# A change to a kernel

A Trainium2 kernel in raw Bass for eight cores. Each change is traced through the code before it is run; then its result is given, and at the end why.

## The inputs

From the reference program:

~~~python
D_MODEL = 1024
BATCH = 8
SEQ = 2048
DEPTH = 1
CHUNK = 64
HEAD_DIM = 64
D_FF = 2816
EPS = 1e-6
NEG_INF = -1e30
H_A = 8
KV_A = 2
G_A = H_A // KV_A
WINDOW_A = 128
BACK_A = WINDOW_A // CHUNK
H_B = 8
BACK_B = 8
REL_CLIP = 128
N_REL = 2 * REL_CLIP + 1
QA = H_A * HEAD_DIM
KVA = KV_A * HEAD_DIM
QB = H_B * HEAD_DIM
D_IN = QA + 2 * KVA + 3 * QB
SPLITS = (QA, QA + KVA, QA + 2 * KVA, QA + 2 * KVA + QB, QA + 2 * KVA + 2 * QB)
D_MIX = QA + QB
N_MOD = 9
kernel_name = "hybrid_chunk_causal_swa_sink_relbias_macaron"
def setup_inputs(seed: int = 0) -> dict:
    key = jax.random.key(seed)
    ks = jax.random.split(key, 32)
    f32 = jnp.float32
    def w(k, shape, fan_in, mult=1.0):
        return jax.random.normal(k, shape, f32) * (mult * fan_in ** -0.5)
    def gain(k, n):
        return 1.0 + 0.05 * jax.random.normal(k, (DEPTH, n), f32)
    def bias(k, n):
        return 0.02 * jax.random.normal(k, (DEPTH, n), f32)
    return {
        "x": jax.random.normal(ks[0], (BATCH, SEQ, D_MODEL), f32),
        "c": jax.random.normal(ks[1], (BATCH, D_MODEL), f32),
        "w_ada": w(ks[2], (DEPTH, D_MODEL, N_MOD * D_MODEL), D_MODEL, 0.3),
        "b_ada": bias(ks[3], N_MOD * D_MODEL),
        "g_pre_ffn1": gain(ks[4], D_MODEL),
        "w_gate1": w(ks[5], (DEPTH, D_MODEL, D_FF), D_MODEL),
        "w_up1": w(ks[6], (DEPTH, D_MODEL, D_FF), D_MODEL),
        "w_down1": w(ks[7], (DEPTH, D_FF, D_MODEL), D_FF),
        "g_post_ffn1": gain(ks[8], D_MODEL),
        "g_pre_mix": gain(ks[9], D_MODEL),
        "w_in": w(ks[10], (DEPTH, D_MODEL, D_IN), D_MODEL),
        "b_in": bias(ks[11], D_IN),
        "sinks_a": jax.random.normal(ks[12], (DEPTH, H_A), f32),
        "rel_bias_b": 0.5 * jax.random.normal(ks[13], (DEPTH, H_B, N_REL), f32),
        "g_grp_a": gain(ks[14], QA),
        "g_grp_b": gain(ks[15], QB),
        "w_out": w(ks[16], (DEPTH, D_MIX, D_MODEL), D_MIX),
        "b_out": bias(ks[17], D_MODEL),
        "g_post_mix": gain(ks[18], D_MODEL),
        "g_pre_ffn2": gain(ks[19], D_MODEL),
        "w_gate2": w(ks[20], (DEPTH, D_MODEL, D_FF), D_MODEL),
        "w_up2": w(ks[21], (DEPTH, D_MODEL, D_FF), D_MODEL),
        "w_down2": w(ks[22], (DEPTH, D_FF, D_MODEL), D_FF),
        "g_post_ffn2": gain(ks[23], D_MODEL),
    }
~~~

## The kernel

This version passes the check below. Parts that the changes do not touch are left out, as marked.

~~~python
import numpy as np
from contextlib import ExitStack
import concourse.bass as bass
import concourse.mybir as mybir
from concourse.bass_utils import run_bass_kernel_spmd
F32 = mybir.dt.float32
BF16 = mybir.dt.bfloat16
AF = mybir.ActivationFunctionType
ALU = mybir.AluOpType
D = 1024
SEQ = 2048
DFF = 2816
NJ = DFF // 128
TPH = 8
NSLOT = 3
NFIRST = 7
EPS = 1e-6
NEGM = -30000.0
ENGS = ('pe', 'act', 'dve', 'pool', 'sp')
class Sched:
    def __init__(self):
        self.ops = {e: [] for e in ENGS}
        self.cnt = {}
# ... lines 24 to 29 left out
        prev = self.reg_prev.setdefault(region, {})
# ... lines 31 to 40 left out
    def op(self, eng, fn, reads=(), writes=(), dma=None, regions=()):
# ... lines 42 to 68 left out
        self.cnt[key] = val
# ... lines 70 to 73 left out
        for r in reads:
            lst = self.readers.setdefault(r, [])
# ... lines 76 to 80 left out
        self.ops[eng].append((sorted(needs.items(), key=str), fn, key, inc))
        return ev
def _win_perm():
    QA0, KA0, VA0, QB0, KB0, VB0 = 0, 512, 640, 768, 1280, 1792
    idx = []
    for g in range(4):
        for kv in range(2):
            h = kv * 4 + g
            idx += list(range(QA0 + h * 64, QA0 + (h + 1) * 64))
# ... lines 90 to 114 stand in the diff
    nc = bass.Bass("TRN2", target_bir_lowering=False)
    def din(name, shape, dt=F32):
        return nc.dram_tensor(name, list(shape), dt, kind="ExternalInput")
    x_d = din("x", [SEQ, D]).ap()
    c_d = din("c", [8, 128]).ap()
    wada_d = din("w_ada", [18, 128, 8, 512]).ap()
    bada_d = din("b_ada", [72, 128]).ap()
    gpre_d = din("g_pre", [24, 128]).ap()
    gpost_d = din("g_post", [24, 128]).ap()
    wgu_d = [din("w_gu1", [11, 128, 8, 512]).ap(), din("w_gu2", [11, 128, 8, 512]).ap()]
    wd_d = [din("w_down1", [11, 128, 2, 1024]).ap(), din("w_down2", [11, 128, 2, 1024]).ap()]
    win_d = din("w_in", [4, 128, 8, 512]).ap()
    win4_d = din("w_in4", [128, 8, 256]).ap()
# ... lines 128 to 138 stand in the diff
    es = ExitStack()
    def sb(name, shape, dt):
        return es.enter_context(nc.sbuf_tensor(name, list(shape), dt))
    X = sb("X", [128, TPH, D], F32)
    HT = sb("HT", [128, 8, 1024], BF16)
    R1 = sb("R1", [128, 11264], F32)
    R2 = sb("R2", [128, 11264], F32)
    RING = sb("RING", [128, NSLOT, 8, 512], BF16)
    KAP = sb("KAP", [128, 512], BF16)
    KBP = sb("KBP", [128, 4, 512], BF16)
# ... lines 149 to 156 stand in the diff
    COLB = sb("COLB", [128, 69], F32)
    MODT = COLA[:, 0:72]
    GMOD = sb("GMOD", [128, 3, 8], F32)
    IDENT = sb("IDENT", [128, 128], F32)
    IDENTB = sb("IDENTB", [128, 128], BF16)
    YB = sb("YB", [128, 1024], BF16)
# ... lines 163 to 169 stand in the diff
    ONES = sb("ONES", [128, 128], BF16)
    PSALL = es.enter_context(nc.psum_tensor("psall", [128, 8, 512], F32))
    PS = [PSALL[:, i, :] for i in range(8)]
    PSB = PSALL[:].bitcast(BF16)
    GT = YB[0:8, 0:256].bitcast(F32)
# ... lines 175 to 178 left out
    XHB = XH[:].bitcast(BF16)
    R1b = R1[:].bitcast(BF16)
    R2b = R2[:].bitcast(BF16)
    RINGF = RING[:].bitcast(F32).rearrange("p s k c -> p s (k c)")
    SG1B = SG[:].bitcast(BF16)[:, 1, :]
    WOUT = R1b[:, 14336:22528].rearrange("p (i k c) -> p i k c", i=2, c=512)
    ADAB = [(R1b[:, 3072:7168], range(6, 14), 0), (R1b[:, 11264:15360], range(0, 8), 1),
            (R1b[:, 7168:11264], range(14, 22), 0), (R1b[:, 18432:22528], range(14, 22), 1)]
    ADAB = [(a.rearrange("p (k c) -> p k c", c=512), [("AT", j, tb) for j in js]) for a, js, tb in ADAB]
    AT = R1b.rearrange("p (b j t) -> p b j t", b=2, t=512)
    R1R = ("R1lo", "R1hi")
    WD = R2b.rearrange("p (j t) -> p j t", t=1024)
    QAT = R2b[:, 0:4096].rearrange("p (g t) -> p g t", t=1024)
    QBT = R2b[:, 4096:8192].rearrange("p (g t) -> p g t", t=1024)
    KBT = R2b[:, 8192:12288].rearrange("p (g t) -> p g t", t=1024)
# ... lines 194 to 203 stand in the diff
        c = stcol[0]
        if c + n > 128:
            c = 0
        stcol[0] = c + n
        return c
# ... lines 209 to 212 left out
    def ring_pump():
        while ring_state['issued'] < len(ring_items):
            i = ring_state['issued']
            slot = ring_slot[i]
# ... lines 217 to 219 left out
            dst, src = ring_items[i](slot)
# ... lines 221 to 251 left out
        def add(tag, item, slot=None):
            plan[tag] = len(ring_items)
            ring_items.append(item)
            if slot is None:
                slot = ring_state['cycle']
                ring_state['cycle'] = (slot + 1) % NSLOT
            ring_slot.append(slot)
        def ada(i, hh, slot=None):
# ... lines 260 to 281 left out
    def ps_key(i):
        return ("ps", i)
    def dma_sp(out, in_, writes, reads=(), ch=None, regions=()):
        S.op('sp', lambda e: e.dma_start(out=out, in_=in_), reads=reads, writes=writes,
             dma=ch, regions=regions)
    def x_load(t, r0, reads=()):
# ... lines 288 to 294 left out
        for n, (i, hh) in enumerate(((1, 0), (1, 1), (0, 0), (0, 1))):
# ... lines 296 to 298 left out
    def setup():
# ... lines 300 to 316 left out
        S.op('dve', lambda e: e.tensor_copy(out=IDENTB[:], in_=IDENT[:]), reads=[("ident",)], writes=[("identb",)])
# ... lines 318 to 321 left out
        S.op('dve', lambda e: e.memset(ONES[0:2, :], 1.0), writes=[("ones",)])
        S.op('dve', lambda e: e.memset(BHL[:], 0.0), writes=[("bhi",), ("blo",)])
        LO0 = R2[:].bitcast(BF16)[0:1, 8192:8192 + 1664]
        S.op('dve', lambda e: e.tensor_copy(out=BHL[0:1, :], in_=BROW0), reads=[("brow", 0)], writes=[("bhi",)],
             regions=("R2",))
# ... lines 327 to 344 stand in the diff
            ins = None
            for cc in range(4):
                for k in range(8):
                    ins = e.matmul(PS[bank][:, cc:cc + 1], lhsT=lhs[:, k, cc * 128:(cc + 1) * 128],
                                   rhs=SC[:, k:k + 1], start=(k == 0), stop=(k == 7))
            return ins
        S.op('pe', fn, reads=keys + [("sc",)], writes=[ps_key(bank)])
        c0 = i * 8 + hh * 4
        S.op('dve', lambda e: e.tensor_tensor(out=MODT[:, c0:c0 + 4], in0=PS[bank][:, 0:4],
                                              in1=COLA[:, c0:c0 + 4], op=ALU.add),
             reads=[ps_key(bank), ("cola",)], writes=[("modt", i, hh)])
    def ada_item(i, hh):
        idx = plans[0][("ada", i, hh)]
# ... lines 358 to 376 left out
    XBUF = [(XHB[:, 0, 0:1024], [("xh", 0)]), (XHB[:, 1, 0:1024], [("xh", 1)]),
            (YB[:], [("yb", 0), ("yb", 1)]), (SG1B, [("sg", 1)])]
    def rstd(c, c3, n=1):
        k0 = [("st", c + i) for i in range(n)]
# ... lines 381 to 394 left out
    def front_scale(src, keys, xb, c3):
        dst, dkeys = XBUF[xb]
        S.op('dve', lambda e: e.tensor_scalar(out=dst, in0=src, scalar1=ST[:, c3:c3 + 1], scalar2=None, op0=ALU.mult),
             reads=keys + [("st", c3)], writes=dkeys)
    def mod_evac(s, k, dst, psrc, pkey, wkeys, on_act):
        rd = [pkey, ("gmod", s), ("modt", 3 * s, 0), ("modt", 3 * s, 1)]
# ... lines 401 to 408 left out
    def back(s, t, xb, bank, split=True):
        src, skeys = XBUF[xb]
        where = lambda k: (bank + 1, (k - 4) * 128) if split and k >= 4 else (bank, k * 128)
        def fn(e):
            ins = None
            for k in range(8):
                bk, c0 = where(k)
                ins = e.transpose(out=PSB[:, bk, c0:c0 + 128], in_=src[:, k * 128:(k + 1) * 128],
                                  identity=IDENTB[:])
            return ins
# ... lines 419 to 427 left out
            def fn(e, t=t, src=src):
                ins = None
                for k in range(8):
                    ins = e.transpose(out=PSB[:, k // 2, (k % 2) * 512 + t * 128:(k % 2) * 512 + (t + 1) * 128],
                                      in_=src[:, k * 128:(k + 1) * 128], identity=IDENTB[:])
                return ins
# ... lines 434 to 477 left out
        last = {}
        for i, (g, jj, tb) in enumerate(order):
            last[g] = i
        for i, (g, jj, tb) in enumerate(order):
# ... lines 482 to 520 left out
                        def fn(e, t=t, hh=hh, bk=bk, g=g):
                            ins = None
                            for j in (2 * g, 2 * g + 1):
                                ins = e.matmul(PS[bk][:], lhsT=AT[:, t // 4, j, (t % 4) * 128:(t % 4 + 1) * 128],
                                               rhs=WD[:, j, hh * 512:(hh + 1) * 512], start=(j == 0), stop=(j == NJ - 1))
                            return ins
# ... lines 527 to 529 left out
                def fn(e, t=t, hh=hh, bk=bk):
                    ins = None
                    for j in range(NJ):
                        ins = e.matmul(PS[bk][:], lhsT=AT[:, t // 4, j, (t % 4) * 128:(t % 4 + 1) * 128],
                                       rhs=WD[:, j, hh * 512:(hh + 1) * 512], start=(j == 0), stop=(j == NJ - 1))
                    return ins
# ... lines 536 to 540 left out
    def mixer(hf):
# ... lines 542 to 548 left out
        def evac_T(dst, bank, bcol, wkey):
            i = ev_i[0]
            ev_i[0] += 1
            if i % 2 == 0:
                S.op('act', lambda e: e.activation(out=dst, in_=PS[bank][:], func=AF.Identity,
                                                   bias=COLB[:, bcol:bcol + 1], scale=1.0),
# ... lines 555 to 559 left out
        def proj_T(tag, g, dst3, gi, bcol, name, tb, bank):
            idx = plan[tag]
            slot = ring_slot[idx]
            def fn(e):
                ins = None
                for k in range(8):
                    ins = e.matmul(PS[bank][:], lhsT=RING[:, slot, k, g * 128:(g + 1) * 128],
                                   rhs=HT[:, k, tb * 512:(tb + 1) * 512], start=(k == 0), stop=(k == 7))
                return ins
            S.op('pe', fn, reads=ring_keys(idx) + [("HT", tb * 4 + tt, k) for tt in range(4) for k in range(8)],
                 writes=[ps_key(bank)])
            dst = dst3[:, gi, tb * 512:(tb + 1) * 512] if gi is not None else dst3[:, tb * 512:(tb + 1) * 512]
            evac_T(dst, bank, bcol, (name, gi, tb))
        def proj_V(tag, t, bank):
            idx = plan[tag]
            slot = ring_slot[idx]
            def fn(e):
                for k in range(8):
                    e.matmul(PS[bank][:], lhsT=HT[:, k, t * 128:(t + 1) * 128], rhs=RING[:, slot, k, 0:512],
                             start=(k == 0), stop=False)
                return e.matmul(PS[bank][:], lhsT=ONES[:, :], rhs=BHL[:, 0:512], start=False, stop=True)
# ... lines 581 to 585 left out
        def proj_VA(tag, t, bank):
            idx = plan[tag]
            slot = ring_slot[idx]
            def fn(e):
                for k in range(8):
                    e.matmul(PS[bank][:, 0:128], lhsT=HT[:, k, t * 128:(t + 1) * 128],
                             rhs=RING[:, slot, k, 128:256], start=(k == 0), stop=False)
                return e.matmul(PS[bank][:, 0:128], lhsT=ONES[:, :], rhs=BHL[:, 512:640], start=False, stop=True)
            S.op('pe', fn, reads=ring_keys(idx) + [("HT", t, k) for k in range(8)] + [("ones",), ("bhi",), ("blo",)],
                 writes=[ps_key(bank)])
            S.op('dve', lambda e: e.tensor_copy(out=VA[:, t, :].rearrange("p (h e) -> p h e", e=65)[:, :, 0:64],
                                                in_=PS[bank][:, 0:128].rearrange("p (h d) -> p h d", d=64)),
                 reads=[ps_key(bank)], writes=[("VA", t)], regions=("R2",))
        S.op('pool', lambda e: e.memset(VA.rearrange("p t (h e) -> p t h e", e=65)[:, :, :, 64:65], 1.0),
             writes=[("vaones",)], regions=("R2",))
        S.op('pool', lambda e: e.memset(VB.rearrange("p t (h e) -> p t h e", e=65)[:, :, :, 64:65], 1.0),
             writes=[("vbones",)], regions=("R2",))
        trio = ((("win", 0), QAT, 48, "QAT"), (("win", 1), QBT, 52, "QBT"), (("win", 2), KBT, 56, "KBT"))
        for t in range(4):
            proj_V(("win", 3, 0), t, t)
        ring_release(plan[("win", 3, 0)])
        if hf == 0:
            setup_tables_ops()
        proj_T(("win", 4, 0), 0, KAT, None, 60, "KAT", 0, 0)
# ... lines 610 to 614 left out
        for tag, dst3, b0, name in trio:
# ... lines 616 to 618 left out
        for hh in range(2):
# ... lines 620 to 625 left out
        def gu_chunk(g, jj, part):
            idx = plan[("gu", 1, g)]
            slot = ring_slot[idx]
            j = g * 2 + jj
            bank = nb()
            def fn(e):
                ins = None
                for k in range(8):
                    ins = e.matmul(PS[bank][:], lhsT=RING[:, slot, k, part * 256 + jj * 128:part * 256 + (jj + 1) * 128],
                                   rhs=HT[:, k, 0:512], start=(k == 0), stop=(k == 7))
                return ins
# ... lines 637 to 650 left out
        early = []
        for tag, dst3, b0, name in trio:
# ... lines 653 to 661 left out
        mid = [(lambda t=t: proj_V(("win", 3, 1), t, nb())) for t in range(5, TPH)]
        mid.append((lambda: ring_release(plan[("win", 3, 1)]), None))
        gus = [(lambda: S.phase("R1lo"), None)]
# ... lines 665 to 668 left out
        count = lambda lst: sum(1 for c in lst if not isinstance(c, tuple))
        def run_chunks(lst, n):
            done = 0
            while lst:
                if isinstance(lst[0], tuple):
                    lst.pop(0)[0]()
                    continue
                if done >= n:
                    return done
# ... lines 678 to 824 stand in the diff
            for grp in range(2):
                S.op('act', (lambda e, grp=grp: e.activation(out=JNK[:, 0:512], in_=XH[:, yb, grp * 512:(grp + 1) * 512],
                                                             func=AF.Square, scale=512.0 ** -0.5,
                                                             accum_out=ST[:, c3 + grp:c3 + grp + 1])),
                     reads=[("xh", yb)], writes=[("sg", 0), ("st", c3 + grp)])
            c5 = newst(2)
            rstd(c3, c5, 2)
            v["o"] = c5
        def o_scale(m, v):
            yb = m % 2
            c5 = v["o"]
            for grp in range(2):
                S.op('dve', (lambda e, grp=grp: e.tensor_scalar(out=YB[:, grp * 512:(grp + 1) * 512],
                                                                in0=XH[:, yb, grp * 512:(grp + 1) * 512],
                                                                scalar1=ST[:, c5 + grp:c5 + grp + 1], scalar2=None,
                                                                op0=ALU.mult)),
                     reads=[("xh", yb), ("st", c5 + grp)], writes=[("yb", grp)])
        def tail_a(m):
            bank = nb()
            def fn(e):
                ins = None
                for k in range(8):
                    ins = e.transpose(out=PSB[:, bank, k * 128:(k + 1) * 128],
                                      in_=YB[:, k * 128:(k + 1) * 128], identity=IDENTB[:])
                return ins
# ... lines 850 to 855 left out
        def tail_b(m):
            hold[0] = True
            for hh in range(2):
                def fn2(e, hh=hh):
                    for k in range(8):
                        e.matmul(PS[6 + hh][:], lhsT=HT[:, k, m * 128:(m + 1) * 128], rhs=WOUT[:, hh, k, :],
                                 start=(k == 0), stop=False)
                    return e.matmul(PS[6 + hh][:], lhsT=ONES[:, :], rhs=BHL[:, 640 + hh * 512:640 + (hh + 1) * 512],
                                    start=False, stop=True)
                S.op('pe', fn2, reads=[("wo", hh)] + [("HT", m, k) for k in range(8)] + [("ones",), ("bhi",), ("blo",)],
                     writes=[ps_key(6 + hh)], regions=("R1hi",))
        def back2(m):
# ... lines 868 to 874 stand in the diff
            def post():
                hold[0] = False
# ... lines 877 to 933 stand in the diff
        o = [(g, jj, 1) for g in range(NFIRST, NFIRST + 3) for jj in range(2)]
        o += [(10, jj, tb) for jj in range(2) for tb in range(2)]
        return o + [(g + 11, jj, 1) for g in range(NFIRST) for jj in range(2)]
    def save_kv():
        S.op('pool', lambda e: e.tensor_copy(out=KAP[:], in_=KAT[:, 512:1024]),
             reads=[("KAT", None, 1)], writes=[("kvp",)], regions=("R2",))
        S.op('pool', lambda e: e.tensor_copy(out=KBP[:], in_=KBT[:, :, 512:1024]),
             reads=[("KBT", j, 1) for j in range(4)], writes=[("kvp",)], regions=("R2",))
        S.op('pool', lambda e: e.tensor_copy(out=VAP[:], in_=VA[:, 4:8, :]),
             reads=[("VA", t) for t in range(4, 8)] + [("vaones",)], writes=[("kvp",)], regions=("R2",))
        S.op('pool', lambda e: e.tensor_copy(out=VBP[:], in_=VB[:, 4:8, :]),
             reads=[("VB", t) for t in range(4, 8)] + [("vbones",)], writes=[("kvp",)], regions=("R2",))
# ... lines 946 to 998 left out
    for n, (i, hh) in enumerate(((1, 0), (1, 1), (0, 0), (0, 1))):
# ... lines 1000 to 1006 left out
    for hf in range(2):
# ... lines 1008 to 1018 left out
    sem_keys = sorted(S.cnt.keys(), key=str)
    sems = {}
    for i, k in enumerate(sem_keys):
        sems[k] = es.enter_context(nc.semaphore(f"s{i}"))
    def run_engine(e, name):
        for needs, fn, key, inc in S.ops[name]:
            for k, v in needs:
                e.wait_ge(sems[k], v)
            ins = fn(e)
            ins.then_inc(sems[key], inc)
        if name == 'sp':
            for k in sem_keys:
                e.wait_ge(sems[k], S.cnt[k])
    with nc.Block() as block:
# ... lines 1033 to 1039 left out
        def _(e):
            run_engine(e, 'dve')
        @block.gpsimd
        def _(e):
            run_engine(e, 'pool')
        @block.sync
# ... lines 1046 to 1052 stand in the diff
    f = lambda a: np.ascontiguousarray(np.asarray(a, dtype=np.float32))
    perm = _win_perm()
    w_in = f(inp["w_in"])[0][:, perm]
# ... lines 1056 to 1074 stand in the diff
        return np.ascontiguousarray(np.concatenate([cols(f(inp[a])[0], 256), cols(f(inp[b])[0], 256)], axis=3))
    def down(a):
        return np.ascontiguousarray(f(inp[a])[0].reshape(11, 2, 128, 1024).transpose(0, 2, 1, 3))
    shared = {
        "w_ada": cols(f(inp["w_ada"])[0], 512), "b_ada": f(inp["b_ada"])[0].reshape(72, 128),
        "g_pre": np.ascontiguousarray(g_pre), "g_post": np.ascontiguousarray(g_post),
# ... lines 1081 to 1090 stand in the diff
    in_maps = []
    for b in range(8):
        m = dict(shared)
        m["x"] = np.ascontiguousarray(x[b])
        m["c"] = np.ascontiguousarray(c[b].reshape(8, 128))
        in_maps.append(m)
# ... lines 1097 to 1105 left out
~~~

## The check

Each version is built for the chip and then run in the instruction-level simulator with its race detector on. The run must end, and the outputs must be finite and agree with the reference within bounds. A version can fail by a data race, a semaphore race, a deadlock, NaN or inf, wrong values, a read of memory that it has not written, or a refusal by the build. The simulator fills memory that was never written with NaN and refuses most reads of bytes that still belong to an earlier tile.

## Change 1, to the kernel above

~~~diff
--- before.py
+++ after.py
@@ -90,25 +90,26 @@
     idx += list(range(QB0, QB0 + 512)) + list(range(KB0, KB0 + 512)) + list(range(VB0, VB0 + 512))
     idx += list(range(KA0, KA0 + 128)) + list(range(VA0, VA0 + 128))
     return np.array(idx, dtype=np.int64)
-AORDER = [0, 4, 1, 5, 2, 6, 3, 7]
+HORDER = [0, 1, 2, 3, 4, 5, 6, 7]
 def _const_tables():
-    q = np.arange(128)[:, None]
-    s = np.arange(128)[None, :]
+    s = np.arange(128)[:, None]
+    q = np.arange(128)[None, :]
     qc = (q >= 64).astype(np.int64)
     sc = (s >= 64).astype(np.int64)
     slopes = np.array([2.0 ** (-8.0 * (i + 1) / 8) for i in range(8)], dtype=np.float64)
-    biasA = np.zeros((128, 8, 2, 128), dtype=np.float32)
+    biasA = np.zeros((128, 2, 8, 128), dtype=np.float32)
     for ko, koff in enumerate((-1, 0)):
         dist = np.abs(q - s - koff * 128).astype(np.float64)
         dchunk = qc - (2 * koff + sc)
         valid = (dchunk >= 0) & (dchunk <= 2)
-        for u, h in enumerate(AORDER):
-            biasA[:, u, ko, :] = np.where(valid, -slopes[h] * dist, NEGM).astype(np.float32)
-    maskB = np.zeros((128, 5, 128), dtype=np.float32)
-    for ko, koff in enumerate((-4, -3, -2, -1, 0)):
+        for h in range(8):
+            b = -slopes[h] * dist
+            biasA[:, ko, h, :] = np.where(valid, b, NEGM).astype(np.float32)
+    maskB = np.zeros((128, 4, 128), dtype=np.float32)
+    for ty, koff in enumerate((0, -1, -2, -4)):
         dchunk = qc - (2 * koff + sc)
         valid = (dchunk >= 0) & (dchunk <= 8)
-        maskB[:, ko, :] = np.where(valid, 0.0, NEGM).astype(np.float32)
+        maskB[:, ty, :] = np.where(valid, 0.0, NEGM).astype(np.float32)
     ident = np.eye(128, dtype=np.float32)
     return biasA * 8.0, maskB * 8.0, ident
 def build_nc(stage=3, dbg=False):
@@ -128,11 +129,11 @@
     bqk_d = din("b_qk", [13, 128]).ap()
     brow_d = din("b_row", [1, 1664]).ap()
     sinks_d = din("sinks", [1, 8]).ap()
-    rbT_d = din("rbT", [128, 5120]).ap()
+    rbT_d = din("rbT", [128, 4096]).ap()
     ggrp_d = din("g_grp", [8, 128]).ap()
     wout_d = din("w_out", [2, 128, 8, 512]).ap()
     biasA_d = din("biasA", [128, 2048]).ap()
-    maskB_d = din("maskB", [128, 640]).ap()
+    maskB_d = din("maskB", [128, 512]).ap()
     ident_d = din("ident", [128, 128]).ap()
     out_d = nc.dram_tensor("out", [SEQ, D], F32, kind="ExternalOutput").ap()
     ggd = nc.dram_tensor("gg_rows", [3, 8, 128], F32, kind="Internal").ap()
@@ -149,8 +150,9 @@
     VAP = sb("VAP", [128, 4, 130], BF16)
     VBP = sb("VBP", [128, 4, 520], BF16)
     GG = sb("GG", [128, 1024], F32)
-    EA = sb("EA", [128, 8, 256], BF16)
-    EB = sb("EB", [128, 8, 640], BF16)
+    EA = sb("EA", [128, 2, 8, 128], BF16)
+    EB = sb("EB", [128, 4, 8, 128], BF16)
+    QPX = sb("QPX", [128, 1024], BF16)
     XH = sb("XH", [128, 2, 1024], F32)
     SG = sb("SG", [128, 2, 512], F32)
     COLA = sb("COLA", [128, 80], F32)
@@ -163,7 +165,8 @@
     GC = sb("GC", [128, 8], F32)
     SC = sb("SC", [128, 8], BF16)
     NHALF = sb("NHALF", [128, 2], F32)
-    SINKN = sb("SINKN", [128, 8], F32)
+    EXPS = sb("EXPS", [128, 8], F32)
+    HALF = sb("HALF", [128, 2], F32)
     SINK = sb("SINK", [128, 8], F32)
     ST = sb("ST", [128, 128], F32)
     BHL = sb("BHL", [128, 1664], BF16)
@@ -194,10 +197,12 @@
     KAT = R2b[:, 12288:13312]
     VA = R2b[:, 13312:14352].rearrange("p (t e) -> p t e", e=130)
     VB = R2b[:, 14352:18512].rearrange("p (t e) -> p t e", e=520)
-    PB = [R2b[:, 18512 + i * 896:18512 + (i + 1) * 896] for i in range(4)]
-    PTB = [R1b[:, 11264 + i * 1024:11264 + i * 1024 + 896] for i in range(3)]
-    SCRF = R1[:, 0:5120]
-    SCRM = R1[:, 5632:6272]
+    NPT = 6
+    PT = [R1b[:, 11264 + i * 512:11264 + (i + 1) * 512] for i in range(NPT)]
+    QAP = [R2b[:, 18512 + i * 1024:18512 + (i + 1) * 1024].rearrange("p (a g q) -> p a g q", a=2, g=4) for i in range(2)]
+    QBP = [v.rearrange("p (h q) -> p h q", q=128) for v in (R2b[:, 20560:21584], QPX[:])]
+    SCRF = R1[:, 0:4096]
+    SCRM = R1[:, 4096:4608]
     S = Sched()
     stcol = [0]
     def newst(n=1):
@@ -327,18 +332,23 @@
         S.op('dve', lambda e: e.tensor_tensor(out=LO0, in0=BROW0, in1=BHL[0:1, :], op=ALU.subtract),
              reads=[("brow", 0), ("bhi",)], writes=[("lo0",)], regions=("R2",))
         dma_sp(BHL[1:2, :], LO0, [("blo",)], reads=[("lo0",)], ch=("c", 19), regions=("R2",))
-        S.op('dve', lambda e: e.tensor_scalar(out=SINKN[:], in0=SINK[:], scalar1=-1.0, scalar2=None, op0=ALU.mult),
-             reads=[("sink",)], writes=[("sinkn",)])
+        S.op('act', lambda e: e.activation(out=EXPS[:], in_=SINK[:], func=AF.Exp),
+             reads=[("sink",)], writes=[("exps",)])
+        S.op('dve', lambda e: e.memset(HALF[:], 0.0), writes=[("half",)])
+        S.op('dve', lambda e: e.memset(HALF[0:64, 0:1], 1.0), writes=[("half",)])
+        S.op('dve', lambda e: e.memset(HALF[64:128, 1:2], 1.0), writes=[("half",)])
     def setup_tables():
-        S.op('pool', lambda e: e.dma_start(out=EA[:].rearrange("p h k -> p (h k)"), in_=biasA_d), writes=[("ea",)],
+        S.op('pool', lambda e: e.dma_start(out=EA[:].rearrange("p a h q -> p (a h q)"), in_=biasA_d), writes=[("ea",)],
              dma=("c", 9))
-        dma_sp(SCRM, maskB_d, [("scrm",)] + [("ptb", i) for i in range(3)], ch=("c", 10), regions=("R1hi",))
+        dma_sp(SCRM, maskB_d, [("scrm",)], ch=("c", 10), regions=("R1lo",))
         dma_sp(SCRF, rbT_d, [("scrf",)], ch=("c", 11), regions=("R1lo",))
     def setup_tables_ops():
-        S.op('dve', lambda e: e.scalar_tensor_tensor(
-            out=EB[:], in0=SCRF.rearrange("p (h k) -> p h k", k=640), scalar=8.0,
-            in1=SCRM.unsqueeze(1).broadcast_to([128, 8, 640]), op0=ALU.mult, op1=ALU.add),
-            reads=[("scrm",), ("scrf",)] + [("ptb", i) for i in range(3)], writes=[("eb",)], regions=R1R)
+        for ty in range(4):
+            S.op('dve', (lambda e, ty=ty: e.scalar_tensor_tensor(
+                out=EB[:, ty, :, :], in0=SCRF[:, ty * 1024:(ty + 1) * 1024].rearrange("p (h q) -> p h q", q=128), scalar=8.0,
+                in1=SCRM[:, ty * 128:(ty + 1) * 128].unsqueeze(1).broadcast_to([128, 8, 128]),
+                op0=ALU.mult, op1=ALU.add)),
+                reads=[("scrm",), ("scrf",)], writes=[("eb",)], regions=("R1lo",))
     def ada_mm(lhs, keys, i, hh):
         bank = 7
         def fn(e):
@@ -678,147 +688,113 @@
                 lst.pop(0)()
                 done += 1
             return done
-        NU = TPH * 8
-        TLAG = 2
-        st = {}
-        def widths(m):
+        units = []
+        for m in range(TPH):
             M = hf * TPH + m
-            return min(M + 1, 5), min(M + 1, 2)
-        def kv_runs(m, n):
-            lo = m - n + 1
-            runs = []
-            if lo < 0:
-                runs.append((True, 4 + lo, -lo))
-            a = max(lo, 0)
-            runs.append((False, a, m - a + 1))
-            return runs
-        def kv_keys(m, n, name, groups):
-            lo = m - n + 1
-            keys = [("kvp",)] if lo < 0 else []
-            for mk in range(max(lo, 0), m + 1):
-                keys += [(name, g, mk // 4) for g in groups]
-            return keys
+            koA = [ko for ko in (-1, 0) if M + ko >= 0]
+            koB = [ko for ko in (-4, -3, -2, -1, 0) if M + ko >= 0]
+            lst = [("A", kv, ko) for kv in range(2) for ko in koA] + [("B", quad, ko) for ko in koB for quad in range(2)]
+            for x, (kind, a, ko) in enumerate(lst):
+                units.append((m, kind, a, ko, x, len(lst)))
+        NU = len(units)
+        SBANKS = (0, 1, 5)
+        tyB = {0: 0, -1: 1, -2: 2, -3: 2, -4: 3}
+        def kv_src(m, koff):
+            mk = m + koff
+            if mk >= 0:
+                ka = KAT[:, mk * 128:(mk + 1) * 128]
+                kb = lambda j: KBT[:, j, mk * 128:(mk + 1) * 128]
+                kk = [("KAT", None, mk // 4)], [("KBT", j, mk // 4) for j in range(4)], [("VA", mk), ("vaones",)], [("VB", mk), ("vbones",)]
+                return ka, kb, VA[:, mk, :], VB[:, mk, :], kk
+            pk = 4 + mk
+            ka = KAP[:, pk * 128:(pk + 1) * 128]
+            kb = lambda j: KBP[:, j, pk * 128:(pk + 1) * 128]
+            return ka, kb, VAP[:, pk, :], VBP[:, pk, :], ([("kvp",)],) * 4
+        def pads(m):
+            qb_ = m % 2
+            tl = slice(m * 128, (m + 1) * 128)
+            qbv = QBP[qb_].rearrange("p (j r) q -> p j r q", r=2)
+            for r in range(2):
+                S.op('pool', (lambda e, r=r: e.tensor_scalar(out=QAP[qb_][:, r, :, :], in0=QAT[:, :, tl],
+                                                             scalar1=HALF[:, r:r + 1], scalar2=None, op0=ALU.mult)),
+                     reads=[("half",)] + [("QAT", g, m // 4) for g in range(4)], writes=[("qap", qb_)], regions=("R2",))
+                S.op('pool', (lambda e, r=r: e.tensor_scalar(out=qbv[:, :, r, :], in0=QBT[:, :, tl],
+                                                             scalar1=HALF[:, r:r + 1], scalar2=None, op0=ALU.mult)),
+                     reads=[("half",)] + [("QBT", g, m // 4) for g in range(4)], writes=[("qbp", qb_)], regions=("R2",))
         def s_unit(u):
-            m, i = u // 8, u % 8
-            slot = u % 2
-            b0 = 2 * slot
-            nB, nA = widths(m)
-            flat = PSALL[:, b0:b0 + 2, :].rearrange("p b c -> p (b c)")
-            r = slice((i % 2) * 64, (i % 2) * 64 + 64)
-            j = i // 2
-            tl = slice(m * 128, (m + 1) * 128)
+            m, kind, a, ko, x, n = units[u]
+            ka, kb, va, vb, kk = kv_src(m, ko)
+            qb_ = m % 2
+            sb_ = SBANKS[u % 3]
+            pi = u % NPT
+            if kind == "A":
+                def fn(e):
+                    e.matmul(PS[sb_][:], lhsT=IDENTB[:], rhs=EA[:, ko + 1, a * 4:(a + 1) * 4, :].rearrange("p h q -> p (h q)"),
+                             start=True, stop=False)
+                    return e.matmul(PS[sb_][:], lhsT=ka, rhs=QAP[qb_][:, a, :, :].rearrange("p g q -> p (g q)"),
+                                    start=False, stop=True)
+                rd = kk[0] + [("qap", qb_), ("ea",), ("identb",)]
+            else:
+                def fn(e):
+                    ins = e.matmul(PS[sb_][:], lhsT=IDENTB[:],
+                                   rhs=EB[:, tyB[ko], a * 4:(a + 1) * 4, :].rearrange("p h q -> p (h q)"),
+                                   start=True, stop=False)
+                    for jj in range(2):
+                        j = a * 2 + jj
+                        ins = e.matmul(PS[sb_][:, jj * 256:(jj + 1) * 256], lhsT=kb(j),
+                                       rhs=QBP[qb_][:, 2 * j:2 * j + 2, :].rearrange("p h q -> p (h q)"),
+                                       start=False, stop=(jj == 1))
+                    return ins
+                rd = kk[1] + [("qbp", qb_), ("eb",), ("identb",)]
+            S.op('pe', fn, reads=rd, writes=[ps_key(sb_)], regions=("R2",))
+            S.op('act', lambda e: e.activation(out=PT[pi], in_=PS[sb_][:], func=AF.Exp, scale=0.125),
+                 reads=[ps_key(sb_)], writes=[("pt", pi)], regions=("R1hi",))
+            if x == n // 2 and m + 1 < TPH and m != 3:
+                pads(m + 1)
+        started = set()
+        def oslot(i, m):
+            bank = 2 + i // 7
+            first = (m, bank) not in started
+            started.add((m, bank))
+            return bank, (i % 7) * 65, first
+        def pv_unit(u):
+            m, kind, a, ko, x, n = units[u]
+            ka, kb, va, vb, kk = kv_src(m, ko)
+            pi = u % NPT
+            slots = [oslot((8 if kind == "B" else 0) + 4 * a + i, m) for i in range(4)]
             def fn(e):
                 ins = None
-                col = 0
-                for prev, t0, n in kv_runs(m, nB):
-                    src = KBP if prev else KBT
-                    k0 = t0 * 128
-                    left = n * 128
-                    while left:
-                        w = min(left, 512 - col % 512)
-                        ins = e.matmul(flat[:, col:col + w], lhsT=QBT[r, j, tl], rhs=src[r, j, k0:k0 + w],
-                                       start=True, stop=True, skip_group_check=True)
-                        col += w
-                        k0 += w
-                        left -= w
-                col = 640
-                for prev, t0, n in kv_runs(m, nA):
-                    src = KAP if prev else KAT
-                    ins = e.matmul(flat[:, col:col + n * 128], lhsT=QAT[r, j, tl], rhs=src[r, t0 * 128:(t0 + n) * 128],
-                                   start=True, stop=True, skip_group_check=True)
-                    col += n * 128
+                for i in range(4):
+                    bk, c, st_ = slots[i]
+                    rhs = va[:, a * 65:(a + 1) * 65] if kind == "A" else vb[:, (4 * a + i) * 65:(4 * a + i + 1) * 65]
+                    ins = e.matmul(PS[bk][:, c:c + 65], lhsT=PT[pi][:, i * 128:(i + 1) * 128], rhs=rhs, start=st_,
+                                   stop=False, skip_group_check=True)
                 return ins
-            S.op('pe', fn, reads=[("QBT", j, m // 4), ("QAT", j, m // 4)] + kv_keys(m, nB, "KBT", [j]) +
-                 kv_keys(m, nA, "KAT", [None]), writes=[ps_key(b0), ps_key(b0 + 1)], regions=("R2",))
-            if i == 0:
-                st[m] = (newst(8), newst(8), newst(8))
-            cA, cB, cE = st[m]
-            wB, wA = nB * 128, nA * 128
-            pk = [ps_key(b0), ps_key(b0 + 1)]
-            S.op('dve', lambda e: e.tensor_tensor_reduce(
-                out=flat[:, 0:wB], in0=flat[:, 0:wB], in1=EB[:, i, 640 - wB:640], scale=-0.125, scalar=3.0e38,
-                op0=ALU.add, op1=ALU.min, accum_out=ST[:, cB + i:cB + i + 1]),
-                reads=pk + [("eb",)], writes=pk + [("st", cB + i)])
-            S.op('dve', lambda e: e.tensor_tensor_reduce(
-                out=flat[:, 640:640 + wA], in0=flat[:, 640:640 + wA], in1=EA[:, i, 256 - wA:256], scale=-0.125,
-                scalar=SINKN[:, i:i + 1], op0=ALU.add, op1=ALU.min, accum_out=ST[:, cA + i:cA + i + 1]),
-                reads=pk + [("ea",), ("sinkn",)], writes=pk + [("st", cA + i)])
-            pb = u % 4
-            S.op('act', lambda e: e.activation(out=PB[pb][:, 0:wB], in_=flat[:, 0:wB], func=AF.Exp, scale=-1.0,
-                                               bias=ST[:, cB + i:cB + i + 1]),
-                 reads=pk + [("st", cB + i)], writes=[("pb", pb)], regions=("R2",))
-            S.op('act', lambda e: e.activation(out=PB[pb][:, wB:wB + wA], in_=flat[:, 640:640 + wA], func=AF.Exp, scale=-1.0,
-                                               bias=ST[:, cA + i:cA + i + 1]),
-                 reads=pk + [("st", cA + i)], writes=[("pb", pb)], regions=("R2",))
-        OG = ((0, 3), (3, 6), (6, 8))
-        def t_unit(u):
-            m, i = u // 8, u % 8
-            nB, nA = widths(m)
-            pb = u % 4
-            pt = u % 3
-            def fn(e):
-                ins = None
-                for b in range(nB + nA):
-                    ins = e.transpose(out=PSB[:, 4, b * 128:(b + 1) * 128], in_=PB[pb][:, b * 128:(b + 1) * 128],
-                                      identity=IDENTB[:])
-                return ins
-            S.op('pe', fn, reads=[("pb", pb), ("identb",)], writes=[ps_key(4)], regions=("R2",))
-            w = (nB + nA) * 128
-            if m < 4 and i in (2, 6):
-                S.op('dve', lambda e: e.tensor_copy(out=PTB[pt][:, 0:w], in_=PSB[:, 4, 0:w]),
-                     reads=[ps_key(4)], writes=[("ptb", pt)], regions=("R1hi",))
-            else:
-                S.op('act', lambda e: e.copy(out=PTB[pt][:, 0:w], in_=PSB[:, 4, 0:w]),
-                     reads=[ps_key(4)], writes=[("ptb", pt)], regions=("R1hi",))
-            a, b = [x for x in OG if x[0] <= i < x[1]][0]
-            if i == b - 1:
-                cA, cB, cE = st[m]
-                S.op('dve', lambda e: e.tensor_tensor(out=ST[:, cE + a:cE + b], in0=SINK[:, a:b], in1=ST[:, cA + a:cA + b],
-                                                      op=ALU.add),
-                     reads=[("sink",)] + [("st", cA + x) for x in range(a, b)], writes=[("st", cE + x) for x in range(a, b)])
-                S.op('act', lambda e: e.activation(out=ST[:, cE + a:cE + b], in_=ST[:, cE + a:cE + b], func=AF.Exp),
-                     reads=[("st", cE + x) for x in range(a, b)], writes=[("st", cE + x) for x in range(a, b)])
-        def pv_unit(u):
-            m, i = u // 8, u % 8
-            nB, nA = widths(m)
-            pt = u % 3
-            a, b = [x for x in OG if x[0] <= i < x[1]][0]
-            def fn(e):
-                ins = None
-                first = i == a
-                for part, n, v, vp, hh, blk0 in ((0, nA, VA, VAP, i % 2, nB), (1, nB, VB, VBP, i, 0)):
-                    c0 = ((i - a) * 2 + part) * 65
-                    blk = blk0
-                    for prev, t0, cnt in kv_runs(m, n):
-                        for t in range(t0, t0 + cnt):
-                            src = vp if prev else v
-                            ins = e.matmul(PS[5][:, c0:c0 + 65], lhsT=PTB[pt][:, blk * 128:(blk + 1) * 128],
-                                           rhs=src[:, t, hh * 65:(hh + 1) * 65], start=first, stop=False,
-                                           skip_group_check=True)
-                            first = False
-                            blk += 1
-                return ins
-            vk = []
-            for name, n, on in (("VA", nA, "vaones"), ("VB", nB, "vbones")):
-                lo = m - n + 1
-                vk += [(on,)] + ([("kvp",)] if lo < 0 else []) + [(name, t) for t in range(max(lo, 0), m + 1)]
-            S.op('pe', fn, reads=[("ptb", pt)] + vk, writes=[ps_key(5)], regions=("R1hi", "R2"))
-            if i != b - 1:
-                return
+            S.op('pe', fn, reads=[("pt", pi)] + kk[2 if kind == "A" else 3], writes=[ps_key(b) for b in sorted(set(s_[0] for s_ in slots))],
+                 regions=("R1hi", "R2"))
+            return x == n - 1
+        def finalize(m):
             yb = m % 2
-            n = b - a
-            cA, cB, cE = st[m]
-            ov = PS[5][:, 0:n * 130].rearrange("p (u a e) -> p u a e", a=2, e=65)
-            c2 = newst(6)
-            zk = [("st", c2 + x) for x in range(2 * n)]
-            S.op('dve', lambda e: e.tensor_tensor(out=ov[:, :, 0, 64], in0=ov[:, :, 0, 64], in1=ST[:, cE + a:cE + b], op=ALU.add),
-                 reads=[ps_key(5)] + [("st", cE + x) for x in range(a, b)], writes=[ps_key(5)])
-            zv = ST[:, c2:c2 + 2 * n].rearrange("p (u a) -> p u a", a=2)
-            S.op('dve', lambda e: e.reciprocal(out=zv, in_=ov[:, :, :, 64]), reads=[ps_key(5)], writes=zk)
-            dst = XH[:, yb, :].rearrange("p (a u e) -> p u a e", a=2, e=64)[:, a:b, :, :]
-            S.op('dve', lambda e: e.tensor_tensor(out=dst, in0=ov[:, :, :, 0:64],
-                                                  in1=zv.unsqueeze(3).broadcast_to([128, n, 2, 64]), op=ALU.mult),
-                 reads=[ps_key(5)] + zk, writes=[("xh", yb)])
+            c = newst(16)
+            stk = lambda c0, n: [("st", c0 + i) for i in range(n)]
+            packs = ((2, 0, 7), (3, 7, 7), (4, 14, 2))
+            for bk_, i0, nh in packs:
+                ov = PS[bk_][:, 0:nh * 65].rearrange("p (h e) -> p h e", e=65)
+                S.op('dve', (lambda e, ov=ov, i0=i0, nh=nh: e.tensor_copy(
+                    out=ST[:, c + i0:c + i0 + nh], in_=ov[:, :, 64:65].rearrange("p h e -> p (h e)"))),
+                    reads=[ps_key(bk_)], writes=stk(c + i0, nh))
+            S.op('dve', lambda e: e.tensor_tensor(out=ST[:, c:c + 8], in0=ST[:, c:c + 8], in1=EXPS[:, 0:8], op=ALU.add),
+                 reads=stk(c, 8) + [("exps",)], writes=stk(c, 8))
+            c2 = newst(16)
+            S.op('dve', lambda e: e.reciprocal(out=ST[:, c2:c2 + 16], in_=ST[:, c:c + 16]),
+                 reads=stk(c, 16), writes=stk(c2, 16))
+            for bk_, i0, nh in packs:
+                ov = PS[bk_][:, 0:nh * 65].rearrange("p (h e) -> p h e", e=65)
+                dst = XH[:, yb, i0 * 64:(i0 + nh) * 64].rearrange("p (h d) -> p h d", d=64)
+                S.op('dve', (lambda e, ov=ov, dst=dst, i0=i0, nh=nh: e.tensor_tensor(
+                    out=dst, in0=ov[:, :, 0:64],
+                    in1=ST[:, c2 + i0:c2 + i0 + nh].unsqueeze(2).broadcast_to([128, nh, 64]), op=ALU.mult)),
+                    reads=[ps_key(bk_)] + stk(c2 + i0, nh), writes=[("xh", yb)])
         def o_norm(m, v):
             yb = m % 2
             c3 = newst(2)
@@ -868,7 +844,9 @@
             gb[0] = 1
             back(2, m, m % 2, 6)
         timers = []
-        def chain(m, u):
+        hold = [False]
+        vt = [0.0]
+        def chain(m):
             v = {}
             def sq():
                 v["p"] = post_square(6, 7)
@@ -877,57 +855,97 @@
                 post_add(m, 6, 7, False, hf, v["p"])
             def fsq():
                 v["f"] = front_square(X[:, m, :], [("X", m)])
-            for n, fn in ((1, lambda: o_norm(m, v)), (2, lambda: o_scale(m, v)), (3, lambda: tail_a(m)), (4, lambda: tail_b(m)),
-                          (5, sq), (6, post), (7, fsq), (8, lambda: front_scale(X[:, m, :], [("X", m)], m % 2, v["f"])),
-                          (9, lambda: back2(m))):
-                timers.append((u + n, fn))
-        u = 0
+            at = vt[0]
+            for dt, cost, fn in ((2.5, 0, lambda: o_norm(m, v)), (2.5, 0, lambda: o_scale(m, v)), (1.0, 0.6, lambda: tail_a(m)),
+                                 (1.8, 3.9, lambda: tail_b(m)), (4.5, 0, sq), (2.5, 0, post), (3.0, 0, fsq),
+                                 (2.5, 0, lambda: front_scale(X[:, m, :], [("X", m)], m % 2, v["f"])),
+                                 (1.2, 0.6, lambda: back2(m))):
+                at += dt
+                timers.append((at, len(timers), cost, fn, m))
+            ready[m] = at
+        def run_due(force=None):
+            while True:
+                due = [t for t in timers if t[0] <= vt[0] or (force is not None and t[4] <= force)]
+                if not due:
+                    return
+                t = min(due)
+                timers.remove(t)
+                t[3]()
+                vt[0] += t[2]
+        def chunk(lst):
+            if hold[0]:
+                return 0
+            n = run_chunks(lst, 1)
+            vt[0] += 1.72 * n
+            return n
+        ready = {}
+        pend = []
+        first = {}
+        for x, un in enumerate(units):
+            first.setdefault(un[0], x)
         n1 = count(early)
         n2 = count(mid)
-        emitted = 0
-        gu0 = None
-        hold = [False]
-        gdone = [0]
-        while u <= NU + TLAG or timers:
-            if u == 32:
-                assert not early
-            if u == 40:
-                assert not mid
+        ngu = 4 * NFIRST
+        done = [0, 0, 0]
+        boost = [0]
+        wd_done = [False]
+        pads(0)
+        u = 0
+        gstart = None
+        while u < NU or pend or timers:
+            m = units[u][0] if u < NU else TPH
             if u < NU:
+                if m == 4 and u == first[4]:
+                    while early:
+                        if not chunk(early):
+                            vt[0] += 1.0
+                        run_due()
+                    pads(4)
+                if m == 5 and u == first[5]:
+                    while mid:
+                        if not chunk(mid):
+                            vt[0] += 1.0
+                        run_due()
                 s_unit(u)
-            due = sorted(x for x in range(len(timers)) if timers[x][0] <= u)
-            fns = [timers[x][1] for x in due]
-            timers[:] = [t for x, t in enumerate(timers) if x not in due]
-            if hold[0]:
-                pass
-            elif u < 32:
-                emitted += run_chunks(early, min(n1, (u + 1) * n1 // 31) - emitted)
-            elif u < 40:
-                run_chunks(mid, 1 if u % 2 else 0)
-            elif gu0 is not None:
-                want = 28 * min(u + 1 - gu0, NU - gu0) // (NU - gu0) + max(0, u + 1 - NU)
-                gdone[0] += run_chunks(gus, want - gdone[0])
-            if u == 30:
-                run_chunks(early, n1)
-            if u == 38:
-                run_chunks(mid, n2)
-            if TLAG <= u < NU + TLAG:
-                t_unit(u - TLAG)
-            if TLAG < u <= NU + TLAG:
-                pv_unit(u - TLAG - 1)
-                if (u - TLAG) % 8 == 0:
-                    chain((u - TLAG) // 8 - 1, u)
-            for fn in fns:
-                fn()
-            if u == 41 and hf == 0:
-                save_kv()
-            if u == 32 + TLAG + 9:
-                gu0 = u + 1
-            if u == NU + TLAG:
+                pend.append(u)
+                vt[0] += 0.45
+            if m < 4:
+                while done[0] < n1 * (u + 1) / first[4] and chunk(early):
+                    done[0] += 1
+            elif m == 4:
+                while done[1] < n2 * (u + 1 - first[4]) / (first[5] - first[4]) and chunk(mid):
+                    done[1] += 1
+            elif 3 in ready and not any(t[4] <= 3 for t in timers):
+                if gstart is None:
+                    gstart = u
+                want = ngu * (u + 1 - gstart) / (NU - gstart) if u < NU else done[2] + 1
+                while done[2] < want and chunk(gus):
+                    done[2] += 1
+            keep = 0 if u >= NU else (5 if boost[0] > 0 else 3)
+            boost[0] -= 1
+            while len(pend) > keep:
+                w = pend.pop(0)
+                last = pv_unit(w)
+                vt[0] += 0.25
+                if last:
+                    mm = units[w][0]
+                    run_due(mm - 2)
+                    finalize(mm)
+                    chain(mm)
+                    boost[0] = 4
+                    break
+            if u >= NU and not pend and not wd_done[0]:
+                wd_done[0] = True
                 S.phase("R2")
                 for q in range(8):
                     wd_piece(1, q)
-            u += 1
+            if u == NU:
+                vt[0] += 0.3
+            run_due()
+            if hf == 0 and m == 5 and u == first[5]:
+                save_kv()
+            if u < NU:
+                u += 1
         run_chunks(gus, 99)
         S.phase("R1hi")
         load_gg(2)
@@ -1046,7 +1064,6 @@
         def _(e):
             run_engine(e, 'sp')
     es.close()
-    mybir.codegen_inst_isa_subclasses(nc)
     return nc
 _NC_CACHE = {}
 def _prep_inputs(inp):
@@ -1056,19 +1073,18 @@
     b_in = f(inp["b_in"])[0][perm]
     biasA, maskB, ident = _const_tables()
     rb = f(inp["rel_bias_b"])[0]
-    q_ = np.arange(128)[:, None]
-    s_ = np.arange(128)[None, :]
-    rbT = np.zeros((128, 8, 5, 128), dtype=np.float32)
-    for ko, koff in enumerate((-4, -3, -2, -1, 0)):
+    s_ = np.arange(128)[:, None]
+    q_ = np.arange(128)[None, :]
+    rbT = np.zeros((128, 4, 8, 128), dtype=np.float32)
+    for ty, koff in enumerate((0, -1, -2, -4)):
         idx = np.clip(q_ - s_ - koff * 128, -128, 128) + 128
-        for h in range(8):
-            rbT[:, h, ko, :] = rb[h][idx]
-    acols = np.concatenate([np.arange(h * 64, (h + 1) * 64) for h in AORDER])
+        for slot, h in enumerate(HORDER):
+            rbT[:, ty, slot, :] = rb[h][idx]
     g_pre = np.concatenate([f(inp["g_pre_ffn1"])[0], f(inp["g_pre_mix"])[0], f(inp["g_pre_ffn2"])[0]]).reshape(24, 128)
     g_post = np.concatenate([f(inp["g_post_ffn1"])[0], f(inp["g_post_mix"])[0], f(inp["g_post_ffn2"])[0]]).reshape(24, 128)
     b_qk = np.concatenate([b_in[0:1536], b_in[2048:2176]]).reshape(13, 128)
     b_row = np.concatenate([b_in[1536:2048], b_in[2176:2304], f(inp["b_out"])[0]]).reshape(1, 1664)
-    g_grp = np.concatenate([f(inp["g_grp_a"])[0][acols], f(inp["g_grp_b"])[0]]).reshape(8, 128)
+    g_grp = np.concatenate([f(inp["g_grp_a"])[0], f(inp["g_grp_b"])[0]]).reshape(8, 128)
     def cols(w, n):
         return np.ascontiguousarray(w.reshape(8, 128, w.shape[1] // n, n).transpose(2, 1, 0, 3))
     def gu(a, b):
@@ -1081,10 +1097,10 @@
         "w_gu1": gu("w_gate1", "w_up1"), "w_gu2": gu("w_gate2", "w_up2"),
         "w_down1": down("w_down1"), "w_down2": down("w_down2"),
         "w_in": cols(w_in[:, 0:2048], 512), "w_in4": cols(w_in[:, 2048:2304], 256)[0], "b_qk": np.ascontiguousarray(b_qk), "b_row": np.ascontiguousarray(b_row),
-        "sinks": np.ascontiguousarray(f(inp["sinks_a"])[0][AORDER].reshape(1, 8)), "rbT": np.ascontiguousarray(rbT.reshape(128, 5120)), "g_grp": np.ascontiguousarray(g_grp),
-        "w_out": cols(np.concatenate([f(inp["w_out"])[0][acols], f(inp["w_out"])[0][512:]]), 512),
+        "sinks": f(inp["sinks_a"]).reshape(1, 8), "rbT": np.ascontiguousarray(rbT.reshape(128, 4096)), "g_grp": np.ascontiguousarray(g_grp),
+        "w_out": cols(f(inp["w_out"])[0], 512),
         "biasA": np.ascontiguousarray(biasA.reshape(128, 2048)),
-        "maskB": np.ascontiguousarray(maskB.reshape(128, 640)), "ident": ident,
+        "maskB": np.ascontiguousarray(maskB.reshape(128, 512)), "ident": ident,
     }
     x = f(inp["x"])
     c = f(inp["c"])
~~~

### Trace

1. Hunks in order.
- `_const_tables`: biasA becomes [key, ko, head, query]; maskB becomes four types for koff 0, -1, -2, -4.
- DRAM: `rbT` 4096 wide, `maskB` 512 wide.
- SBUF: EA and EB reshaped, QPX added, SINKN replaced by EXPS and HALF.
- Views: PB and PTB replaced by six PT slots, QAP and QBP; SCRM moves to R1lo.
- Setup: exp of the sinks, half masks, EB built by four ops.
- Mixer: scores computed transposed, in banks 0, 1, 5; outputs in banks 2, 3, 4; `pads`, `finalize`.
- Driver: `chain` runs on virtual time `vt`.
- `codegen_inst_isa_subclasses` removed.
- Host: rbT, g_grp, sinks and w_out in natural head order.

2. Tables. Is one type enough for koff -2 and -3? For -2, `dchunk` is 4+qc-sc, in 3..5; for -3 it is 5..7; both always valid. The distance for -2 is at least 256-127=129, so it clips to 128, as do -3 and -4. For -4, dchunk is 7..9, so type 3 has its own mask. `tyB = {0: 0, -1: 1, -2: 2, -3: 2, -4: 3}` matches. EB is 8·rb plus the mask already scaled by 8, and `scale=0.125` undoes it. Closed.

3. Space. EA stays 4096 B per partition. EB goes from 10240 to 8192, and QPX adds 2048. EXPS replaces SINKN and HALF adds 8 B. Views: PT ends at 11264+3072=14336, where WOUT starts. QAP covers 18512 to 20560, QBP[0] 20560 to 21584, below 22528. SCRM in R1 floats is 4096:4608, bf16 8192:9216; the old SCRF already covered bf16 0:10240 under R1lo, so the phase that guards SCRF covers SCRM too.

4. Score operands. QAT[g] holds head g in rows 0-63 and head 4+g in rows 64-127 (`h = kv * 4 + g`). HALF column 0 is 1 on rows 0-63, column 1 on rows 64-127. So `QAP[qb_][:, a, :, :]` times KAT gives heads 4a..4a+3, matching `EA[:, ko + 1, a*4:(a+1)*4]`. For B, head 2j+r sits in slot 2j+r and j = 2a+jj fills columns jj*256, matching EB. The zero half multiplies finite K rows. GpSimd only touches SBUF here. HALF's three memsets are on DVE ahead of the pads, which name ("half",).

5. Do the score groups accumulate correctly? The bias matmul starts over all 512 columns and sets their bits; the later ones have start False and add. In B the jj=0 matmul covers 0:256 with stop False, and jj=1 covers 256:512 with stop True. The PSUM page of the Trainium skill says stop has no effect on data. Whether the group check objects to the half-covered stop cannot be settled from the printed lines; a small risk.

6. PV packing. Slot i goes to bank 2+i//7, column (i%7)*65, at most 390. Order for m=0: A kv0 slots 0-3 start bank 2; A kv1 slots 4-6 continue it and slot 7 starts bank 3; B quad 0 slots 8-11 continue bank 3; quad 1 slots 12, 13 continue and 14 starts bank 4. Only the first matmul in each bank clears bits, and later columns find them clear and overwrite, which is the one-start idiom of the skill's PSUM page. `slots` is computed at emission, in PE order. `finalize(mm)` is emitted before any PV of mm+1, because of the `break`.

7. PT reuse. s_unit(u) writes PT[u%6], so unit u-6 must already have its PV emitted. After each trip pend is at most 5: with keep 5 a length of 6 pops at least once, and `break` comes only after a pop. So before s_unit(u) pend holds at most u-5..u-1. Closed. Score banks rotate by 3, with exp emitted right after each score unit.

8. Query pads. pads(m+1) is emitted at x == n//2 of m and writes buffer (m+1)%2, last read by m-1, whose scores are all emitted. pads(4) waits until `early` is drained at first[4]; the remaining QAT/QBT halves belong there. For m=0, pads(0) is before the loop.

9. Do banks 6 and 7 stay safe between tail_b(m) and post(m)? `chunk` returns 0 under `hold`, but tail_a(m+1) and back2(m-1) are timers and ignore it. Offsets from chain start: tail_a 6.0, tail_b 7.8, post 14.8, back2 21.5. The dangerous gap between chains is below 13.7, where back2(m) falls inside the next window. The tightest is hf=0, m=0 to 1 (4 and 8 units). The size of `early` is in omitted lines; trio 12, plus K, VA and V pieces suggests about 18. By hand, unit 3's PV ends at vt 11.03, so chain 0 starts there. By u=11 vt is 19.69; tail_a and tail_b raise it to 24.19. u=12 gives 24.89, u=13 25.59, u=14 26.29, when unit 11 is popped. The gap is 15.3. tail_b(1) at 34.09 follows back2(0) at 32.53; tail_a(1) at 32.29 follows post(0) at 25.83. Narrow but ordered.

10. Other gaps. From m=4, 14 units cost 9.8 plus 5.1 for PE tails, 14.9, plus chunks. m=2 and m=3 have 10 and 12 units plus early chunks. hf=1 always has 14 units. All exceed 13.7.

11. XH and HT. finalize(m) writes XH[m%2] after `run_due(mm - 2)`, so back2(m-2) is already emitted. tail_a(4) overwrites HT tile 4 after `early`, and tiles 5-7 after `mid` is drained at first[5]. `gus` reads HT 0:512 only when no timer with m <= 3 remains.

12. ST columns. Each m takes 32 in finalize plus a few; 128 columns give more than two rounds, while the longest-lived value waits through one finalize. No live value is overwritten.

13. K/V of the previous half. mk=-1 gives pk 3 and mk=-4 gives pk 0, filled by save_kv from tiles 4-7, emitted at first[5] of hf=0 after `mid`. hf=0 never has mk below 0.

14. Termination and phases. At u == NU, vt grows by 0.3 each trip, so timers fire. `S.phase("R2")` runs once pend is empty, and the remaining timers touch XH, HT, YB and R1hi, not R2. Every wait names an earlier-emitted op, so no cycle forms in the printed parts.

15. Numbers. Exp without a maximum: normalised inputs give logits of a few units, and masked ones give exp(-30000)=0. EXPS is added to columns c..c+7, the A heads. Each query has its own chunk valid, so Z is positive. Host order of g_grp and w_out is natural, matching `i0 * 64`.

16. Builder questions. `ov[:, :, 64:65].rearrange("p h e -> p (h e)")` merges a stride-65 dim with a size-1 dim; a strict merge would refuse it, but a size-1 dim is normally droppable. The codegen call went away along with the printed `tensor_tensor_reduce` uses; omitted lines could hold another.

17. Forecast: no certain fault is found. The riskiest access is back2(0) on banks 6 and 7 against tail_b(1), closed by the 15.3 gap and `t = min(due)`. What remains is the group stop and the builder's view of the merge.

Verdict before the run: it passes the check (chance of passing: 82 in 100).

### Result

The version passed the check.

## Why change 1 passed

A near version failed with a data race:

~~~text
RaceCondition: Serialization hazard (Pool instruction with Q7 core 0 reading SBUF partitions 64-79 then Pool instruction with Q7 core 4 reading SBUF partitions 64-79): the earlier instruction is Pool instruction #126 and engine Pool is only synchronized with Pool instructions through #124 when the current instruction issues; two Q7 cores both reading, or both writing, the same 16 SBUF partitions at the same time can corrupt data and hang the Pool engine (seen on trn2 hardware). Make the Pool engine wait for the earlier instruction's completion before it issues the current one.
Earlier instruction:
[cut]
~~~

From that version to this one:

~~~diff
--- before.py
+++ after.py
@@ -167,4 +167,5 @@
     NHALF = sb("NHALF", [128, 2], F32)
     EXPS = sb("EXPS", [128, 8], F32)
+    HALF = sb("HALF", [128, 2], F32)
     SINK = sb("SINK", [128, 8], F32)
     ST = sb("ST", [128, 128], F32)
@@ -334,4 +335,7 @@
         S.op('act', lambda e: e.activation(out=EXPS[:], in_=SINK[:], func=AF.Exp),
              reads=[("sink",)], writes=[("exps",)])
+        S.op('dve', lambda e: e.memset(HALF[:], 0.0), writes=[("half",)])
+        S.op('dve', lambda e: e.memset(HALF[0:64, 0:1], 1.0), writes=[("half",)])
+        S.op('dve', lambda e: e.memset(HALF[64:128, 1:2], 1.0), writes=[("half",)])
     def setup_tables():
         S.op('pool', lambda e: e.dma_start(out=EA[:].rearrange("p a h q -> p (a h q)"), in_=biasA_d), writes=[("ea",)],
@@ -603,7 +607,4 @@
                                                 in_=PS[bank][:, 0:128].rearrange("p (h d) -> p h d", d=64)),
                  reads=[ps_key(bank)], writes=[("VA", t)], regions=("R2",))
-        for v in (R2b[:, 18512:21584], QPX[:]):
-            S.op('pool', (lambda e, v=v: e.memset(v, 0.0)), writes=[("qap", 0), ("qap", 1), ("qbp", 0), ("qbp", 1)],
-                 regions=("R2",))
         S.op('pool', lambda e: e.memset(VA.rearrange("p t (h e) -> p t h e", e=65)[:, :, :, 64:65], 1.0),
              writes=[("vaones",)], regions=("R2",))
@@ -715,9 +716,10 @@
             qbv = QBP[qb_].rearrange("p (j r) q -> p j r q", r=2)
             for r in range(2):
-                rows = slice(r * 64, r * 64 + 64)
-                S.op('pool', (lambda e, r=r, rows=rows: e.tensor_copy(out=QAP[qb_][rows, r, :, :], in_=QAT[rows, :, tl])),
-                     reads=[("QAT", g, m // 4) for g in range(4)], writes=[("qap", qb_)], regions=("R2",))
-                S.op('pool', (lambda e, r=r, rows=rows: e.tensor_copy(out=qbv[rows, :, r, :], in_=QBT[rows, :, tl])),
-                     reads=[("QBT", g, m // 4) for g in range(4)], writes=[("qbp", qb_)], regions=("R2",))
+                S.op('pool', (lambda e, r=r: e.tensor_scalar(out=QAP[qb_][:, r, :, :], in0=QAT[:, :, tl],
+                                                             scalar1=HALF[:, r:r + 1], scalar2=None, op0=ALU.mult)),
+                     reads=[("half",)] + [("QAT", g, m // 4) for g in range(4)], writes=[("qap", qb_)], regions=("R2",))
+                S.op('pool', (lambda e, r=r: e.tensor_scalar(out=qbv[:, :, r, :], in0=QBT[:, :, tl],
+                                                             scalar1=HALF[:, r:r + 1], scalar2=None, op0=ALU.mult)),
+                     reads=[("half",)] + [("QBT", g, m // 4) for g in range(4)], writes=[("qbp", qb_)], regions=("R2",))
         def s_unit(u):
             m, kind, a, ko, x, n = units[u]
~~~

The easiest place to break was `pads`, where half of the partitions must become zero on Pool. The passing lines run every copy from partition 0 over all partitions: `in0=QAT[:, :, tl]`, `scalar1=HALF[:, r:r + 1]`, `op0=ALU.mult`. The multiply also writes the zero half, so the near version's zero memset is not needed. The one printed access that starts at partition 64, `HALF[64:128, 1:2]`, is on DVE.

The near version used `in_=QAT[rows, :, tl]` and `in_=QBT[rows, :, tl]`. With r=1 the operand starts at partition 64, so Q7 core 0 reads 64-79. A following full-width Pool instruction reads 64-79 with core 4. The message names exactly those cores, both reading, with Pool synchronised only through #124 while the earlier instruction is #126.

The later instruction is not named. It is likely the first Pool instruction of `rstd`, called in `o_norm(0)` right after `pads(2)`; the r=0 copies stop at partition 63. `rstd` also stands in the kernel before the change, where every printed Pool compute instruction starts at partition 0, so each partition keeps its core.

The deciding rule comes from the message: two Q7 cores reading, or both writing, the same 16 partitions need a completion wait between them. The count from the operand's start partition is a settled fact.

On a chip. No chip run of this version is shown, and a pass in the simulator leaves that open.

The trace in hindsight. The forecast was right. No step decided the Pool question: step 4 closed Pool with "GpSimd only touches SBUF here", true, but never asked which Q7 core serves which partitions. Steps 4, 6, 7 and 8 hold up for operands, packing and slots, except for one reason in step 6: `finalize(mm)` precedes the PVs of mm+1 because it is called right after the last `pv_unit` of mm and before the next pop, not because of the `break`.

Step 10 is false at the end: "From m=4, 14 units cost 9.8". Unit 97 of the second half is popped at u=100, so the last gap has 11 score trips and 14 pops, 4.95+3.5=8.45. With 5.1 that is 13.55, below 13.7 until `gus` chunks are added.

Step 9 rests on a guess of 18 early chunks; step 8's query halves, step 11's `gus` and step 16's other uses rest on left-out lines. The pass settles step 5's group stop and step 16's merge and removed codegen call.

To carry over. When Pool compute instructions on partition slices are added, count the Q7 cores from each operand's start partition and compare them with neighbouring full-width Pool instructions that read, or write, the same 16 partitions with no completion wait between.
